# A change to a kernel

A Trainium2 kernel in raw Bass. Each change is traced through the code before it is run; then its result is given, and at the end why.

## The inputs

From the reference program:

~~~python
D_MODEL = 1024
BATCH = 1
SEQ = 512
DEPTH = 1
DEC_BATCH = 8
DEC_SEQ = 4
PAST_LEN = 2048
PAGE_SIZE = 128
HEAD_DIM = 64
D_ATT = D_MODEL
N_ATT_HEADS = D_ATT // HEAD_DIM
D_SSM = D_MODEL
N_SSM_HEADS = D_SSM // HEAD_DIM
N_SSM_GROUPS = 2
D_STATE = 128
CONV_WIDTH = 4
CONV_DIM = D_SSM + 2 * N_SSM_GROUPS * D_STATE
SSD_CHUNK = 128
D_MIX = D_ATT + D_SSM
DILATED_CONFIGS = ((128, 1), (512, 4), (2048, 16))
MAX_WINDOW = 2048
ATT_BLOCK = 128
PEER_HEADS = 8
PEER_NKEYS = 128
PEER_EXPERTS = PEER_NKEYS * PEER_NKEYS
PEER_TOPK = 16
PEER_DKEY = 256
PEER_BLOCK = 128
LN_EPS = 1e-5
RMS_EPS = 1e-5
ALPHA = (2 * DEPTH) ** 0.25
BETA = (8 * DEPTH) ** -0.25
Q_OFF = 0
K_OFF = D_ATT
V_OFF = 2 * D_ATT
Z_OFF = 3 * D_ATT
XBC_OFF = Z_OFF + D_SSM
DT_OFF = XBC_OFF + CONV_DIM
N_IN = DT_OFF + N_SSM_HEADS
kernel_name = 'hybrid_ssd_dilated_peer_step'
~~~

The reference program's inputs, by name, type and shape:

~~~text
x_prompt: float32 [1, 512, 1024]
x_sample: float32 [8, 4, 1024]
cache_k: float32 [1, 8, 2048, 16, 64]
cache_v: float32 [1, 8, 2048, 16, 64]
state_conv: float32 [1, 8, 3, 1536]
state_ssm: float32 [1, 8, 16, 64, 128]
w_in: float32 [1, 1024, 5648]
conv_w: float32 [1, 1536, 4]
conv_b: float32 [1, 1536]
dt_bias: float32 [1, 16]
a_log: float32 [1, 16]
d_skip: float32 [1, 16]
ssm_norm_g: float32 [1, 1024]
w_out: float32 [1, 2048, 1024]
ln1_g: float32 [1, 1024]
ln1_b: float32 [1, 1024]
peer_wq: float32 [1, 1024, 2048]
peer_keys: float32 [1, 2, 128, 128]
peer_u: float32 [1, 16384, 1024]
peer_v: float32 [1, 16384, 1024]
ln2_g: float32 [1, 1024]
ln2_b: float32 [1, 1024]
~~~

## The kernel

This version passes the check below. Parts that the changes do not touch are left out, as marked.

~~~python
import math
from contextlib import ExitStack
import numpy as np
import concourse.bass as bass
from concourse import mybir
F32 = mybir.dt.float32
U32 = mybir.dt.uint32
F32R = mybir.dt.float32r
I32 = mybir.dt.int32
ALU = mybir.AluOpType
ACT = mybir.ActivationFunctionType
AX = mybir.AxisListType
P = 128
D = 1024
DC = D // P
SEQ, NB, NT = 512, 8, 4
NS = NB * NT
TOK = SEQ + NS
HALF = TOK // 2
QT = SEQ // P
TILES = QT + 1
H, E = 16, 64
GR, N = 2, 128
# ... lines 24 to 41 left out
FOLD = P // NS
RING = 8
SLOTS_S = SLOTS // FOLD
def rows(i):
    return P if i < QT else NS
# ... lines 47 to 61 left out
def constants():
# ... lines 63 to 73 left out
    same = (l // NT == i // NT) & (l < NS) & (i < NS)
# ... lines 75 to 77 left out
    cols = {
        "fold": np.tile(np.eye(NS, dtype=np.float32), (FOLD, 1)),
# ... lines 80 to 99 left out
        self.sem, self.base, self.n = sem, 0, 0
# ... lines 101 to 104 left out
    def wait(self, eng):
        eng.wait_ge(self.sem, self.base + self.n)
    def enter(self, i, per):
        self.outer, self.per = self.base + self.n, per
# ... lines 109 to 112 left out
def layer(nc, t):
    ctx = ExitStack()
    with ctx:
        def sem(name):
            return ctx.enter_context(nc.semaphore(name))
# ... lines 118 to 125 left out
        with nc.sbuf_tensor("arena", [P, 206 * KW], F32) as arena:
# ... lines 127 to 133 left out
        def cut(at, *dims):
            n = int(np.prod(dims))
            assert at * KW + n <= 206 * KW, (at, dims)
            return shaped(arena[:, int(at * KW):int(at * KW) + n], dims)
# ... lines 138 to 142 left out
        def const(name):
            at, w = CONST_AT[name]
            return consts[:, at:at + w]
        ident, ones = const("ident"), const("ones")
# ... lines 147 to 149 left out
        mixT = cut(84, 16, TOK)
# ... lines 151 to 174 left out
        dtb, alog, dskip = small(60, H), small(76, H), small(92, H)
# ... lines 176 to 179 left out
        eacs, wend, etot = small(456, H), small(472, H), small(488, H)
# ... lines 181 to 184 left out
        bank = ctx.enter_context(nc.psum_tensor("bank", [P, 8, 512], F32))
# ... lines 186 to 208 left out
        def copy_cache(sp, side, x):
            src, dst = (("cache_k", "o_ks"), ("cache_vall", "o_vsall"))[side]
            cutout = lambda ap, lo: ap.rearrange("b s d -> b (s d)")[:, bass.ds(x * CHUNK + lo, CHUNK)]\
                .rearrange("b (s n) -> s b n", n=PIECE)
            sp.dma_start(cutout(t[dst], 0), cutout(t[src], NT * D)).then_inc(copied, 16)
# ... lines 214 to 232 left out
        def act_project(act):
            for c in range(DC):
                act.wait_ge(x_in[c // 4], 16)
                act.copy(xs[0][:, c, 0:TOK], xraw[:, c]).then_inc(x_hi, 1)
            act.wait_ge(dtw_in, 32)
            act.copy(dtw[0], dtw_raw).then_inc(x_hi, 1)
            def hi(x, s, free):
                act.wait_ge(w_raw[s], x * 16 + 16)
                act.wait_ge(*free)
                act.copy(ws[0][:, s], wraw[:, s]).then_inc(w_hi, 1)
# ... lines 243 to 302 left out
        def dve_project(dve):
# ... lines 304 to 320 left out
            with dve.Fori(0, VG // 2) as x:
                for n in range(2 * TILES):
                    s, i = n // TILES, n % TILES
                    dve.wait_ge(rows_ready, x * 10 + (n + 1))
                    dve.tensor_copy(vz[0:rows(i), i, bass.ds(x * 512 + s * 256, 256)], bank[0:rows(i), 4 + n % 2, 0:2 * P]).then_inc(rows_kept, 1)
        after = {}
# ... lines 327 to 391 left out
        def sp_states(sp):
# ... lines 393 to 397 left out
            sp.wait_ge(rows_kept, 4 * TILES + 2)
# ... lines 399 to 419 left out
        def sp_attend(sp):
            sp.wait_ge(rows_ready, VG * TILES)
# ... lines 422 to 442 left out
            sp.wait_ge(rows_kept, VG * TILES + 2)
# ... lines 444 to 456 left out
        def pool_qdiag0(pool):
            pool.wait_ge(rows_ready, VG * TILES)
# ... lines 459 to 462 left out
        def pe_attend(pe):
            pe.wait_ge(feat_kept, FT + 2)
            pe.wait_ge(rows_kept, VG * TILES + 2)
# ... lines 466 to 565 left out
        def dve_attend(dve):
            def bias(n):
# ... lines 568 to 574 left out
                dve.scalar_tensor_tensor(sst[:, n % 3, 0:k], bank[:, n % 2, 0:k], E ** -0.5, bst[:, h % 2, SEQ - k:SEQ],
                                         ALU.mult, ALU.add).then_inc(s_free, 1)
                dve.wait_ge(s_free, n + 1)
                dve.tensor_reduce(nmax[:, n % 4:n % 4 + 1], sst[:, n % 3, 0:k], AX.X, ALU.max, negate=True).then_inc(max_ready, 1)
            def norm(n):
                k = (n % QT + 1) * P
                dve.wait_ge(exp_done, n + 1)
                dve_chain(dve.reciprocal(rden[:, n % 4:n % 4 + 1], den[:, n % 4:n % 4 + 1]))
                dve_chain.wait(dve)
                dve.tensor_scalar(sst[:, n % 3, 0:k], sst[:, n % 3, 0:k], rden[:, n % 4:n % 4 + 1], None, ALU.mult).then_inc(scaled, 1)
            def place_q(b):
                if b >= 2:
                    dve.wait_ge(k_used, 4 * (b - 1))
                for r in range(2):
                    dve.tensor_copy(by_chunk(qflat[b % 2][E * r:E * r + E], r),
                                    qk[E * r:E * r + E, 0:DC, SEQ + b * NT:SEQ + (b + 1) * NT].rearrange("p (g c) n -> p g c n", g=2)).then_inc(qd_ready, 1)
            def dec_bias(b):
# ... lines 592 to 597 left out
                dve.scalar_tensor_tensor(sdec[:, KEYS:KALL], bank[:, 6, NEWK:NEWK + NS], E ** -0.5, sbias[:, own:own + NS],
                                         ALU.mult, ALU.add).then_inc(d_biased, 1)
                dve.wait_ge(d_biased, b + 1)
                dve.tensor_reduce(dmax, sdec, AX.X, ALU.max, negate=True).then_inc(d_max, 1)
            def dec_norm(b):
# ... lines 603 to 605 left out
                dve.tensor_scalar(sdec, sdec, drec, None, ALU.mult).then_inc(d_scaled, 1)
# ... lines 607 to 637 left out
        def act_attend(act):
# ... lines 639 to 643 left out
            def keep(n):
# ... lines 645 to 648 left out
                act.copy(ptst[:, n % 2, 0:k], bank[:, 2 + n % 2, 0:k]).then_inc(pt_kept, 1)
            def out(h):
                r = slice(E * (h % 2), E * (h % 2) + E)
                act.wait_ge(pv_done, QT * (h + 1))
                act.copy(mixT[r, h // 2, 0:SEQ], bank[r, 4, :]).then_inc(att_kept, 1)
# ... lines 654 to 656 left out
            def dec_kept(b, second):
                act.wait_ge(d_turned, 2 * b + 1 + second)
                if not second:
                    if b:
                        act.wait_ge(d_pv, b)
                    act.copy(ptdec[:, 0:4], bank[:, 7, :].rearrange("p (k n) -> p k n", n=P)).then_inc(d_kept, 1)
                else:
                    act_chain(act.copy(ptdec[:, 4:KB], bank[:, 7, 0:(KB - 4) * P].rearrange("p (k n) -> p k n", n=P)))
                    act.copy(ptnew[0:NS], bank[0:NS, 7, 3 * P:4 * P]).then_inc(d_kept, 1)
            act.wait_ge(ks_turned, 1)
            act.copy(ksam.rearrange("p (b n) -> p b n", b=2), bank[0:NS, 5:7, :]).then_inc(ks_kept, 1)
# ... lines 668 to 681 left out
        class Events:
            def __init__(self, sem, names):
                self.sem, self.counts, n = sem, {}, 0
                for i in range(TILES):
# ... lines 686 to 689 left out
            def count_done(self, i, name, instruction):
                self.seen += 1
                assert self.counts[i, name] == self.seen, (i, name)
                instruction.then_inc(self.sem, 1)
            def wait(self, eng, i, name):
                eng.wait_ge(self.sem, self.counts[i, name])
# ... lines 696 to 710 stand in the diff
        hn_stored = [sem(f"hn_stored{s}") for s in range(2)]
        xtok, btok = cut(10, D), cut(18, GR, N)
        xdt, xw = cut(20, D), cut(24, D)
        hT = cut(28, 2, D)
        yb, yu = cut(36, D), cut(40, D)
        esb, xsb, msb = cut(153, 2, 4, P), cut(157, 2, 4, P), cut(161, 2, 4, P)
        cbs = cut(165, GR, P)
        normg, zs = cut(166, D), cut(170, D)
        yo = cut(174, D)
        h0, hn = cut(179, 2, D), cut(187, 2, D)
        cm = cut(195, GR, NB, NS)
        bm = cut(197, NB, GR * N)
        ssq = stat[:, 0:2]
        rstd = stat[:, 2:4]
        def per_head(v, r, heads=H):
            return v.unsqueeze(2).to_broadcast([r, heads, E])
        def by_head(a, r):
            return a[0:r].rearrange("p (h e) -> p h e", e=E)
        def two_banks(b, r):
            return bank[0:r, b:b + 2, :].rearrange("p b (h e) -> p (b h) e", e=E)
        def sp_ssd(sp):
# ... lines 732 to 747 stand in the diff
            dve_ssd.wait(act, QT, f"hn{b}")
            act.dma_start(t["o_hs"][b], hn[:, b % 2]).then_inc(hn_stored[b % 2], 16)
        def pool_ssd_run(pool):
            pool.wait_ge(d_out, D_DONE)
            pool.wait_ge(att_kept, H)
            pool.wait_ge(dve_chain.sem, after["dA"])
            pool.memset(hT[:, 0], 0.0).then_inc(zeroed, 1)
            for i in range(TILES):
                r, sfx = rows(i), "" if i < QT else "_s"
                if i == QT:
                    pool_ssd.count_done(i, "dam", pool.tensor_tensor(
                        dAm[0:r].rearrange("p (b h) -> p b h", h=H), dA[0:r, i].unsqueeze(1).to_broadcast([r, NB, H]),
                        const("seqrow")[0:r].unsqueeze(2).to_broadcast([r, NB, H]), ALU.mult))
                    for g in range(GR):
                        pool_ssd.count_done(i, f"cmask{g}", pool.tensor_tensor(
                            cm[:, g], xc[:, 10 + g, SEQ:].unsqueeze(1).to_broadcast([P, NB, NS]),
                            const("seqcol").rearrange("p (b n) -> p b n", n=NS), ALU.mult))
                for q in heads4:
                    if q >= 2:
                        pe_ssd.wait(pool, i, f"seg{q - 2}")
                    elif i > 0:
                        pe_ssd.wait(pool, i - 1, f"seg{q + 2}")
# ... lines 770 to 775 stand in the diff
            for i in range(TILES):
                r, sfx, c0 = rows(i), "" if i < QT else "_s", i * P
                def seg(q):
                    pool_ssd.wait(pe, i, f"X{q}")
                    if q >= 2:
                        act_ssd.wait(pe, i, f"E{q - 2}")
                    o = bank[0:r, 4 + q % 2, 0:4 * r].rearrange("p (h n) -> p h n", n=r)
                    pe.matmul(o, ones[0:r, 0:r], xsb[0:r, q % 2, :, 0:r], start=True, stop=False)
                    pe.matmul(o, const("ntri" + sfx)[0:r, 0:r], dA[0:r, i, 4 * q:4 * q + 4].unsqueeze(2).to_broadcast([r, 4, r]),
                              start=False, stop=False)
                    pe_ssd.count_done(i, f"seg{q}", pe.matmul(o, ident[0:r, 0:r],
                                  const("hide" + sfx)[0:r, 0:r].unsqueeze(1).to_broadcast([r, 4, r]), start=False, stop=True))
                def intra(q):
                    dve_ssd.wait(pe, i, f"M{q}")
                    for k in range(4):
                        h = 4 * q + k
# ... lines 792 to 803 stand in the diff
                for c in range(8):
                    pe.transpose(bank[0:r, c // 4, (c % 4) * P:(c % 4 + 1) * P], xc[:, c, c0:c0 + r], ident)
                for g in range(GR):
                    mm = pe.transpose(bank[0:r, 2, g * N:(g + 1) * N], xc[:, 8 + g, c0:c0 + r], ident)
                pe_ssd.count_done(i, "x_turned", mm)
                if i == 0:
                    pe.wait_ge(dve_chain.sem, after["dA"])
                pe.matmul(bank[0:r, 3, 0:H], const("tri" + sfx)[0:r, 0:r], dA[0:r, i], start=True, stop=True)
                end = ones if i < QT else const("same_s")
                mm = pe.matmul(bank[0:r, 3, H:2 * H], end[0:r, 0:r], dA[0:r, i], start=True, stop=True)
                if i == QT:
                    pool_ssd.wait(pe, i, "dam")
                    mm = pe.matmul(bank[:, 3, 2 * H:2 * H + NB * H], ones[0:r, :], dAm[0:r], start=True, stop=True)
                pe_ssd.count_done(i, "sums", mm)
                act_ssd.wait(pe, i, "b_kept")
                for g in range(GR):
                    mm = pe.matmul(bank[0:r, 2, g * r:(g + 1) * r], xc[:, 8 + g, c0:c0 + r], xc[:, 10 + g, c0:c0 + r],
                                   start=True, stop=True)
                pe_ssd.count_done(i, "cb", mm)
# ... lines 823 to 830 stand in the diff
                        pe.wait_ge(zeroed, 5)
                    else:
                        dve_ssd.wait(pe, i - 1, "hn")
                    for g in range(GR):
                        mm = pe.matmul(bank[:, g, :], xc[:, 10 + g, c0:c0 + r], hT[:, i % 2, g * 512:(g + 1) * 512], start=True, stop=True)
                    pe_ssd.count_done(i, "inter", mm)
# ... lines 837 to 839 left out
                seg(3)
                intra(2)
                intra(3)
                if i < QT:
                    act_ssd.wait(pe, i, "E3")
# ... lines 845 to 870 stand in the diff
                    pe_ssd.wait(act, i - 1, "state")
                act_ssd.count_done(i, "x_kept", act.copy(xtok[0:r].rearrange("p (b n) -> p b n", b=2), bank[0:r, 0:2, :]))
                act_ssd.count_done(i, "b_kept", act.copy(btok[0:r], bank[0:r, 2, 0:GR * N].rearrange("p (g n) -> p g n", n=N)))
                pe_ssd.wait(act, i, "sums")
                act_ssd.count_done(i, "eacs", act.activation(eacs[0:r], bank[0:r, 3, 0:H], ACT.Exp))
                if i < QT:
                    act_ssd.count_done(i, "etot", act.activation(etot, bank[:, 3, H:2 * H], ACT.Exp))
                else:
# ... lines 879 to 887 stand in the diff
                    pe_ssd.wait(act, i, f"seg{q}")
                    if q >= 2:
                        dve_ssd.wait(act, i, f"M{q - 2}")
                    act_ssd.count_done(i, f"E{q}", act.activation(
# ... lines 892 to 897 stand in the diff
                for g in range(GR):
                    act_ssd.count_done(i, f"sq{g}", act.activation(yu[0:r, g * 512:(g + 1) * 512], yb[0:r, g * 512:(g + 1) * 512], ACT.Square,
                                                               accum_out=ssq[0:r, g:g + 1]))
                dve_ssd.wait(act, i, "var")
# ... lines 902 to 908 stand in the diff
            for i in range(TILES):
                r = rows(i)
                pe_ssd.wait(dve, i, "sums")
                act_ssd.wait(dve, i, "etot")
                dve_chain(dve.tensor_copy(tmpa[0:r, 0], bank[0:r, 3, 0:H]))
                dve_chain.wait(dve)
                if i:
                    act_ssd.wait(dve, i - 1, "wexp")
                dve_ssd.count_done(i, "wdiff", dve.tensor_tensor(wsum[0:r], bank[0:r, 3, H:2 * H], tmpa[0:r, 0], ALU.subtract))
                act_ssd.wait(dve, i, "x_kept")
                dve_ssd.count_done(i, "xdt", dve.tensor_tensor(by_head(xdt, r), by_head(xtok, r), per_head(dt[0:r, i], r), ALU.mult))
                act_ssd.wait(dve, i, "wexp")
                dve_ssd.wait(dve, i, "xdt")
                dve_ssd.count_done(i, "xw", dve.tensor_tensor(by_head(xw, r), by_head(xdt, r), per_head(wend[0:r], r), ALU.mult))
# ... lines 923 to 926 left out
                act_ssd.wait(dve, i, "cb_kept")
                for q in heads4:
                    act_ssd.wait(dve, i, f"E{q}")
                    if q >= 2:
                        pe_ssd.wait(dve, i, f"y{q - 2}")
                    elif i:
                        pe_ssd.wait(dve, i - 1, f"y{q + 2}")
                    dve_ssd.count_done(i, f"M{q}", dve.tensor_tensor(
                        msb[0:r, q % 2, :, 0:r], esb[0:r, q % 2, :, 0:r], cbs[0:r, q // 2, 0:r].unsqueeze(1).to_broadcast([r, 4, r]), ALU.mult))
                if i < QT:
                    if i == 0:
                        dve.wait_ge(zeroed, 5)
                    else:
                        dve_ssd.wait(dve, i - 1, "hn")
                        pe_ssd.wait(dve, i - 1, "inter")
                    dve_ssd.count_done(i, "hd", dve.tensor_tensor(by_head(hT[:, (i + 1) % 2], P), by_head(hT[:, i % 2], P), per_head(etot, P), ALU.mult))
# ... lines 943 to 949 stand in the diff
                            dve.wait_ge(hn_stored[b % 2], 16 * (b // 2))
                        dve_ssd.count_done(i, f"hd{b}", dve.tensor_tensor(by_head(hn[:, b % 2], P), by_head(h0[:, b % 2], P),
                                                                      per_head(decs[:, b * H:(b + 1) * H], P), ALU.mult))
# ... lines 953 to 969 stand in the diff
                dve_ssd.count_done(i, "u", dve.tensor_tensor(yb[0:r], yb[0:r], zs[0:r], ALU.mult))
                act_ssd.wait(dve, i, "sq1")
                dve_ssd.count_done(i, "var", dve.tensor_scalar(rstd[0:r], ssq[0:r], 1.0 / 512, EPS, ALU.mult, ALU.add))
                act_ssd.wait(dve, i, "root")
                dve_ssd.count_done(i, "rstd", dve.reciprocal(rstd[0:r], rstd[0:r]))
                dve_ssd.wait(dve, i, "rstd")
                if i:
                    act_ssd.wait(dve, i, "out_kept")
                for g in range(GR):
                    c = slice(g * 512, (g + 1) * 512)
                    dve_ssd.count_done(i, f"n{g}", dve.scalar_tensor_tensor(yo[0:r, c], yb[0:r, c], rstd[0:r, g:g + 1], normg[0:r, c], ALU.mult, ALU.mult))
# ... lines 981 to 993 stand in the diff
        def layer_norm(dve, n, i, dst, work, g, b, product, loaded):
            r, s, step = rows(i), n % 2, ln_step
            x, residual = work[0:r, s], loaded()
            step(dve.scalar_tensor_tensor(x.rearrange("p (b n) -> p b n", b=2), residual.rearrange("p (b n) -> p b n", b=2), ALPHA,
                                          product, ALU.mult, ALU.add))
            lnm["sum", n] = step.base + step.n
            step.wait(dve)
            for k in range(2):
                step(dve.bn_stats(bst6[0:r, s, 6 * k:6 * k + 6], x[:, k * 512:(k + 1) * 512]))
            step.wait(dve)
            step(dve.bn_aggr(mv[0:r, s], bst6[0:r, s]))
            step.wait(dve)
            step(dve.tensor_scalar(mv[0:r, s, 1:2], mv[0:r, s, 1:2], EPS, None, ALU.add))
            lnm["var", n] = step.base + step.n
            dve.wait_ge(ln_root, n + 1)
            step(dve.reciprocal(mv[0:r, s, 1:2], mv[0:r, s, 1:2]))
            step.wait(dve)
            step(dve.tensor_scalar(x, x, mv[0:r, s, 0:1], mv[0:r, s, 1:2], ALU.subtract, ALU.mult))
            step.wait(dve)
            step(dve.tensor_tensor(x, x, g[0:r], ALU.mult))
            step.wait(dve)
            step(dve.tensor_tensor(dst, x, b[0:r], ALU.add))
            lnm["out", n] = step.base + step.n
        def act_root(act, n, i):
# ... lines 1018 to 1052 stand in the diff
                if c % 4 == 3:
# ... lines 1054 to 1083 stand in the diff
        QF = 2 * PH
        qT, skT = cut(66, 2, TOK), cut(74, 2, P)
        uraw = [overlay(at, DC, P) for at in (75, 79, 159, 163)]
        us = overlay(84, 4, DC, P, kind=F32R), overlay(50, 4, DC, P, kind=F32R)
        u_in, u_hi, u_lo = [sem(f"u_in{s}") for s in range(4)], sem("u_hi"), sem("u_lo")
        sall = cut(10, TILES, QF, PK)
        skT_in = sem("skT_in")
        q_ready, q_kept, s_ready, s_kept = (sem(n) for n in ("q_ready", "q_kept", "s_ready", "s_kept"))
        sall_zeroed = sem("sall_zeroed")
        def sp_query(sp):
# ... lines 1094 to 1096 left out
            for x in (5, 6, 12, 13, 14, 15):
                copy_cache(sp, 1, x)
# ... lines 1099 to 1102 left out
        def hi_of(act, s, q):
            act.wait_ge(u_in[s], q * 16 + 16)
            act.copy(us[0][:, s], uraw[s]).then_inc(u_hi, 1)
        def pool_query(pool):
            pool.wait_ge(mixed, TILES)
# ... lines 1108 to 1116 left out
        def pe_query(pe):
            pe.wait_ge(h_lo, 2 * TILES)
            pe.wait_ge(skT_in, 16)
            pe.wait_ge(ln_step.sem, lnm["out", QT])
# ... lines 1121 to 1142 left out
        def act_query(act):
            act.sem_inc(q_kept, 2)
            act.wait_ge(mixed, TILES)
            for s in range(4):
                hi_of(act, s, 0)
            with act.Fori(0, QF // 4) as k:
                for s in range(4):
# ... lines 1150 to 1152 left out
                    act.copy(qT[:, s % 2].rearrange("p (h n) -> p h n", h=2), bank[:, 2 * (s % 2):2 * (s % 2) + 2, 0:HALF]).then_inc(q_kept, 1)
                    hi_of(act, s, k + 1)
        def dve_query(dve):
            dve.sem_inc(s_kept, 4)
            dve.wait_ge(sall_zeroed, 1)
            with dve.Fori(0, QF // 4) as k:
                for s in range(4):
# ... lines 1160 to 1163 left out
                    dve.tensor_copy(sall[0:NS, QT, bass.ds(f, 1)].rearrange("p o n -> p (o n)"), bank[0:NS, 5 + 2 * (s % 2), 0:P]).then_inc(s_kept, 1)
# ... lines 1165 to 1205 left out
            def tile(scores, exps, kept):
                step(dve.tensor_copy(sc, scores))
                step.wait(dve)
                top16(lambda f: sc[:, f], PK, lambda f, k: sv[:, f, K8 * k:K8 * k + K8], lambda f, k: su[:, f, K8 * k:K8 * k + K8], QF)
                step.wait(dve)
                step(dve.tensor_copy(si, su))
                v = sv.rearrange("p (h s) k -> p h s k", s=2)
                step(dve.tensor_tensor(cand, v[:, :, 0].unsqueeze(3).to_broadcast([P, PH, TOPK, TOPK]),
                                       v[:, :, 1].unsqueeze(2).to_broadcast([P, PH, TOPK, TOPK]), ALU.add))
                step.wait(dve)
                flat = cand.rearrange("p h a b -> p h (a b)")
                top16(lambda f: flat[:, f], TOPK * TOPK, lambda f, k: cv[:, f, K8 * k:K8 * k + K8],
                      lambda f, k: cu[:, f, K8 * k:K8 * k + K8], PH)
                step.wait(dve)
                step(dve.tensor_scalar(ca, cu, 4, None, ALU.logical_shift_right))
                step(dve.tensor_scalar(cb_, cu, 15, None, ALU.bitwise_and))
                step.wait(dve)
                step(dve.tensor_copy(caf[:, 0], ca))
                step(dve.tensor_copy(caf[:, 1], cb_))
                step(dve.tensor_tensor(cv2, cv, cv[:, :, 0:1].to_broadcast([P, PH, TOPK]), ALU.subtract))
                shifted = step.n
                step.wait(dve)
                if kept is not None:
                    dve.wait_ge(ch_turned, kept)
                iv = si.rearrange("p (h s) k -> p h s k", s=2)
                for side in range(2):
                    step(dve.tensor_tensor(hot, caf[:, side].unsqueeze(3).to_broadcast([P, PH, TOPK, TOPK]),
                                           const("iota")[:, 0:TOPK].unsqueeze(1).unsqueeze(1).to_broadcast([P, PH, TOPK, TOPK]), ALU.is_equal))
                    step.wait(dve)
                    step(dve.tensor_tensor(hot, hot, iv[:, :, side].unsqueeze(2).to_broadcast([P, PH, TOPK, TOPK]), ALU.mult))
                    step.wait(dve)
                    step(dve.tensor_reduce(chosen[:, side].rearrange("p (h k) -> p h k", k=TOPK), hot, AX.X, ALU.add))
                    step.wait(dve)
                dve.wait_ge(gate_exp, exps)
                step(dve.tensor_reduce(hsum, cv2, AX.X, ALU.add))
                step.wait(dve)
                step(dve.reciprocal(hrec, hsum))
                step.wait(dve)
                step(dve.tensor_tensor(chosen[:, 2].rearrange("p (h k) -> p h k", k=TOPK), cv2,
                                       hrec.unsqueeze(2).to_broadcast([P, PH, TOPK]), ALU.mult))
                step.wait(dve)
                return shifted
# ... lines 1248 to 1331 left out
        def act_up(act):
# ... lines 1333 to 1350 left out
            with act.Fori(0, DT) as i:
                block(i + 2, i * PER_TILE + after["shifted"])
                act.wait_ge(ch_turned, i + 2)
                act.copy(slotT[:, :, bass.ds(i * P, P)], bank[:, 6, 0:3 * P].rearrange("p (j n) -> p j n", j=3)).then_inc(ch_kept, 1)
            act.wait_ge(topk.sem, after["sparse"])
            for g in range(FOLD):
                for dst, src in ((rowsS, rows4), (gateS, gate4)):
                    act.dma_start(dst[g * NS:(g + 1) * NS], src[0:NS, g * SLOTS_S:(g + 1) * SLOTS_S]).then_inc(folded, 16)
# ... lines 1359 to 1413 left out
        def dot(dve, r, turn, h, w, j):
            dve.wait_ge(row_in[r], turn * 16 + 16)
            dve.scalar_tensor_tensor(gring[r], gring[r], 1.0, h, ALU.mult, ALU.mult, accum_out=w[:, bass.ds(j, 1)]).then_inc(row_done, 1)
        def weighted_row(dve, r, turn, acc, w, j, g):
            dve.wait_ge(row_in[r], turn * 16 + 16)
            dve.wait_ge(row_done, g)
            dve.scalar_tensor_tensor(acc, gring[r], w[:, bass.ds(j, 1)], acc, ALU.mult, ALU.add).then_inc(row_done, 1)
# ... lines 1421 to 1492 left out
        def act_values(act):
            for s in range(4):
                act.wait_ge(a_stored[s], 16 * (GROUPS + 1))
            def pair(x):
                for j in range(8):
# ... lines 1498 to 1500 left out
                    act.copy(vs[0][:, j], vraw[:, k]).then_inc(v_hi, 1)
                    act.wait_ge(weighted, x * 8 + (j + 9))
                    act.copy(ga[0][:, j], prod[j % 2]).then_inc(ga_hi, 1)
# ... lines 1504 to 1530 left out
        def dve_values(dve):
# ... lines 1532 to 1540 left out
            def pair(x, row):
                for j in range(8):
# ... lines 1543 to 1548 left out
                    dve.tensor_tensor(prod[j % 2].rearrange("p (s n) -> p s n", n=SLAB),
                                      agrp[par][:, k].rearrange("p (s n) -> p s n", n=SLAB),
                                      ggrp[par].rearrange("p (s a n) -> p s a n", a=GRP, n=SLAB)[:, :, k], ALU.mult).then_inc(weighted, 1)
# ... lines 1552 to 1559 left out
            def gate_rows(n, w, gates):
                dve.wait_ge(w_gelu, n)
                dve.tensor_tensor(w, w, gates, ALU.mult).then_inc(w_ready, 1)
# ... lines 1563 to 1580 left out
        def sp_final(sp):
# ... lines 1582 to 1584 left out
            for n, i in enumerate(LAST):
                sp.wait_ge(ln_step.sem, lnm["out", TILES + n])
                s = (TILES + n) % 2
                sp.dma_start(t["o_y"][i * P:i * P + rows(i)], yres[0:rows(i), s]).then_inc(y_stored[s], 16)
# ... lines 1589 to 1595 left out
        def dve_final(dve):
            dve.wait_ge(ln2_in, 32)
            for n, i in enumerate(LAST):
                def loaded(n=n, i=i):
                    if i == DT:
                        dve.wait_ge(row_done, 2 * UROWS)
                    elif i == QT:
                        dve.wait_ge(unfolded, 1)
                    else:
                        dve.wait_ge(vp_done, PK + 8)
                    if n >= 2:
                        dve.wait_ge(y_stored[(TILES + n) % 2], 16 * (n // 2))
                    return h1[0:rows(i), i]
# ... lines 1609 to 1658 left out
            pe_up(pe)
            pe_values(pe)
            pe_final(pe)
        @block.sync
        def _(sp):
            sp_project(sp)
# ... lines 1665 to 1672 stand in the diff
            sp_final(sp)
            sp.wait_ge(stored, stores[0])
def lay_out(a):
    f = {k: np.asarray(v) for k, v in a.items()}
    tok = np.concatenate([f["x_prompt"].reshape(SEQ, D), f["x_sample"].reshape(NS, D)], 0)
    w = f["w_in"][0]
    blocks = lambda m: m.reshape(DC, P, m.shape[1] // P, P).transpose(2, 1, 0, 3)
    qkv_z = np.concatenate([w[:, 4 * D:4 * D + XF * P], w[:, 0:2 * D], w[:, 2 * D:4 * D]], 1)
    across = lambda v: np.broadcast_to(v[None, :], (P, v.shape[0]))
    perseq = lambda m, n: m.transpose(2, 0, 1).reshape(n, P, -1).transpose(1, 0, 2)
    ins = {
# ... lines 1684 to 1686 left out
        "w_in": blocks(qkv_z),
# ... lines 1688 to 1734 left out
~~~

## The check

Each version is built for the chip and then run in the instruction-level simulator with its race detector on. The run must end, and the outputs must be finite and agree with the reference within bounds. A version can fail by a data race, a semaphore race, a deadlock, NaN or inf, wrong values, a read of memory that it has not written, or a refusal by the build. The simulator fills memory that was never written with NaN and refuses most reads of bytes that still belong to an earlier tile.

## Change 1, to the kernel above

~~~diff
--- before.py
+++ after.py
@@ -696,15 +696,15 @@
         heads4 = range(4)
         seqs = range(NB)
         pe_ssd = Events(sem("pe_ssd"), lambda i:
-            ["x_turned", "sums", "cb", "seg0", "seg1"] + (["out_turned"] if i else []) + (["inter"] if i < QT else []) +
-            ["y0", "seg2", "y1", "seg3", "y2", "y3"] + (["state"] if i < QT else [f"state{b}" for b in seqs] + ["last_turned"]))
+            ["x_turned", "sums", "cb", "seg0", "seg1"] + (["out_turned"] if 0 < i < QT else []) + (["inter"] if i < QT else []) +
+            ["y0", "seg2", "y1", "seg3", "y2", "y3"] + (["state"] if i < QT else ["out_turned"] + [f"state{b}" for b in seqs] + ["last_turned"]))
         act_ssd = Events(sem("act_ssd"), lambda i:
-            ["x_kept", "b_kept", "eacs", "etot", "cb_kept"] + (["out_kept"] if i else []) + ["wexp", "E0", "E1", "E2", "E3", "zsilu", "sq0", "sq1", "root"] +
-            (["last_kept"] if i == QT else []))
+            ["x_kept", "b_kept", "eacs", "etot", "cb_kept"] + (["out_kept"] if 0 < i < QT else []) + ["wexp", "E0", "E1", "E2", "E3", "zsilu"] +
+            (["out_kept"] if i == QT else []) + ["sq0", "sq1", "root"] + (["last_kept"] if i == QT else []))
         dve_ssd = Events(sem("dve_ssd"), lambda i:
             ["wdiff", "xdt", "xw"] + (["bmask"] if i == QT else []) + ["M0", "M1", "M2", "M3"] +
-            ([x for b in seqs for x in (f"hd{b}", f"hn{b}")] if i == QT else ["hd", "hn"]) +
-            ["t_inter", "y_add", "xD", "y_full", "u", "var", "rstd", "n0", "n1"])
+            (["xD", "y_add"] + [x for b in seqs for x in (f"hd{b}", f"hn{b}")] + ["t_inter"] if i == QT else ["hd", "hn", "t_inter", "y_add", "xD"]) +
+            ["y_full", "u", "var", "rstd", "n0", "n1"])
         pool_ssd = Events(sem("pool_ssd"), lambda i: (["dam", "cmask0", "cmask1"] if i == QT else []) + ["X0", "X1", "X2", "X3"])
         normg_in = sem("normg_in")
         h0_in = [sem(f"h0_in{s}") for s in range(2)]
@@ -732,16 +732,12 @@
             sp.wait_ge(d_out, D_DONE)
             sp.wait_ge(att_kept, H)
             sp.dma_start(normg, t["ssm_norm_g"]).then_inc(normg_in, 16)
-            for b in seqs:
-                if b >= 2:
-                    pe_ssd.wait(sp, QT, f"state{b - 2}")
-                    dve_ssd.wait(sp, QT, f"hd{b - 2}")
-                sp.dma_start(h0[:, b % 2], t["state_ssm"][b]).then_inc(h0_in[b % 2], 16)
-                if b == 1:
-                    for x in range(11, 16):
-                        copy_cache(sp, 0, x)
-                    for x in range(5):
-                        copy_cache(sp, 1, x)
+            for b in range(2):
+                sp.dma_start(h0[:, b], t["state_ssm"][b]).then_inc(h0_in[b], 16)
+            for x in range(11, 16):
+                copy_cache(sp, 0, x)
+            for x in range(5):
+                copy_cache(sp, 1, x)
             dve_ssd.wait(sp, QT - 1, "hn")
             store(sp, t["o_hp"], hT[:, QT % 2])
         def act_store_states(act, b):
@@ -770,6 +766,24 @@
                     pool_ssd.count_done(i, f"X{q}", pool.tensor_tensor(
                         xsb[0:r, q % 2, :, 0:r], const("tri" + sfx)[0:r, 0:r].unsqueeze(1).to_broadcast([r, 4, r]),
                         dA[0:r, i, 4 * q:4 * q + 4].unsqueeze(2).to_broadcast([r, 4, r]), ALU.mult))
+        def turn_out(pe, n, b0):
+            dve_ssd.wait(pe, n, "n1")
+            for c in range(8):
+                mm = pe.transpose(bank[:, b0 + c // 4, (c % 4) * P:(c % 4) * P + rows(n)], yo[0:rows(n), c * P:(c + 1) * P],
+                                  ident[0:rows(n), 0:rows(n)])
+            return mm
+        def pe_state(pe, b):
+            pe.wait_ge(h0_in[b % 2], 16 * (b // 2 + 1))
+            if b:
+                dve_ssd.wait(pe, QT, f"hn{b - 1}")
+            else:
+                act_ssd.wait(pe, QT, "out_kept")
+                dve_ssd.wait(pe, QT, "y_add")
+            for g in range(GR):
+                pe.matmul(bank[0:NS, 6 + g, :], cm[:, g, b], h0[:, b % 2, g * 512:(g + 1) * 512], start=(b == 0), stop=(b == NB - 1))
+                mm = pe.matmul(bank[:, 4 + g, :], bm[0:NS, b, g * N:(g + 1) * N], xw[0:NS, g * 512:(g + 1) * 512],
+                               start=True, stop=True)
+            pe_ssd.count_done(QT, f"state{b}", mm)
         def pe_ssd_run(pe):
             pe.wait_ge(d_out, D_DONE)
             pe.wait_ge(silu_done, XF + 1)
@@ -792,12 +806,6 @@
                         mm = pe.matmul(bank[0:r, 6 + h // 8, (h % 8) * E:(h % 8 + 1) * E], msb[0:r, q % 2, k, 0:r],
                                        xdt[0:r, h * E:(h + 1) * E], start=True, stop=True)
                     pe_ssd.count_done(i, f"y{q}", mm)
-                def turn_out(n):
-                    dve_ssd.wait(pe, n, "n1")
-                    for c in range(8):
-                        mm = pe.transpose(bank[:, c // 4, (c % 4) * P:(c % 4) * P + rows(n)], yo[0:rows(n), c * P:(c + 1) * P],
-                                          ident[0:rows(n), 0:rows(n)])
-                    return mm
                 if i:
                     dve_ssd.wait(pe, i - 1, "y_add")
                     act_ssd.wait(pe, i - 1, "cb_kept")
@@ -823,8 +831,8 @@
                 seg(0)
                 seg(1)
                 act_ssd.wait(pe, i, "x_kept")
-                if i:
-                    pe_ssd.count_done(i, "out_turned", turn_out(i - 1))
+                if 0 < i < QT:
+                    pe_ssd.count_done(i, "out_turned", turn_out(pe, i - 1, 0))
                     act_ssd.wait(pe, i, "out_kept")
                 if i < QT:
                     if i == 0:
@@ -845,26 +853,14 @@
                     for g in range(GR):
                         mm = pe.matmul(bank[:, 4 + g, :], btok[:, g], xw[:, g * 512:(g + 1) * 512], start=True, stop=True)
                     pe_ssd.count_done(i, "state", mm)
-                else:
-                    act_ssd.wait(pe, i, "E3")
-                    for b in seqs:
-                        pe.wait_ge(h0_in[b % 2], 16 * (b // 2 + 1))
-                        if b:
-                            dve_ssd.wait(pe, i, f"hn{b - 1}")
-                        for g in range(GR):
-                            pe.matmul(bank[0:r, g, :], cm[:, g, b], h0[:, b % 2, g * 512:(g + 1) * 512], start=(b == 0), stop=(b == NB - 1))
-                            mm = pe.matmul(bank[:, 4 + g, :], bm[0:r, b, g * N:(g + 1) * N], xw[0:r, g * 512:(g + 1) * 512],
-                                           start=True, stop=True)
-                        pe_ssd.count_done(i, f"state{b}", mm)
-                    pe_ssd.count_done(i, "last_turned", turn_out(QT))
+        def keep_out(act, i, n, name, b0):
+            act_ssd.count_done(i, name, act.copy(
+                mixT[:, 8:16, n * P:n * P + rows(n)].rearrange("p (b c) n -> p b c n", b=2),
+                bank[:, b0:b0 + 2, :].rearrange("p b (c n) -> p b c n", n=P)[:, :, :, 0:rows(n)]))
         def act_ssd_run(act):
             act.wait_ge(d_out, D_DONE)
             for i in range(TILES):
                 r = rows(i)
-                def keep_out(n, name):
-                    act_ssd.count_done(i, name, act.copy(
-                        mixT[:, 8:16, n * P:n * P + rows(n)].rearrange("p (b c) n -> p b c n", b=2),
-                        bank[:, 0:2, :].rearrange("p b (c n) -> p b c n", n=P)[:, :, :, 0:rows(n)]))
                 pe_ssd.wait(act, i, "x_turned")
                 if i:
                     dve_ssd.wait(act, i - 1, "xD")
@@ -879,9 +875,9 @@
                     act_ssd.count_done(i, "etot", act.activation(decs, bank[:, 3, 2 * H:2 * H + NB * H], ACT.Exp))
                 pe_ssd.wait(act, i, "cb")
                 act_ssd.count_done(i, "cb_kept", act.copy(cbs[0:r, :, 0:r], bank[0:r, 2, 0:GR * r].rearrange("p (g n) -> p g n", n=r)))
-                if i:
+                if 0 < i < QT:
                     pe_ssd.wait(act, i, "out_turned")
-                    keep_out(i - 1, "out_kept")
+                    keep_out(act, i, i - 1, "out_kept", 0)
                 dve_ssd.wait(act, i, "wdiff")
                 act_ssd.count_done(i, "wexp", act.activation(wend[0:r], wsum[0:r], ACT.Exp))
                 for q in heads4:
@@ -892,6 +888,8 @@
                         esb[0:r, q % 2, :, 0:r], bank[0:r, 4 + q % 2, 0:4 * r].rearrange("p (h n) -> p h n", n=r), ACT.Exp))
                 act_ssd.count_done(i, "zsilu", act.activation(zs[0:r], vz[0:r, i, D:2 * D], ACT.Silu))
                 if i == QT:
+                    pe_ssd.wait(act, i, "out_turned")
+                    keep_out(act, i, i - 1, "out_kept", 4)
                     for b in seqs:
                         act_store_states(act, b)
                 dve_ssd.wait(act, i, "u")
@@ -902,7 +900,7 @@
                 act_ssd.count_done(i, "root", act.activation(rstd[0:r], rstd[0:r], ACT.Sqrt))
                 if i == QT:
                     pe_ssd.wait(act, i, "last_turned")
-                    keep_out(QT, "last_kept")
+                    keep_out(act, i, QT, "last_kept", 4)
         def dve_ssd_run(dve):
             dve.wait_ge(normg_in, 16)
             dve.wait_ge(consts_in, 96)
@@ -943,7 +941,18 @@
                     pe_ssd.wait(dve, i, "state")
                     dve_ssd.wait(dve, i, "hd")
                     dve_ssd.count_done(i, "hn", dve.tensor_tensor(by_head(hT[:, (i + 1) % 2], P), by_head(hT[:, (i + 1) % 2], P), two_banks(4, P), ALU.add))
-                else:
+                def skip():
+                    dve_ssd.count_done(i, "xD", dve.tensor_tensor(by_head(yu, r), by_head(xtok, r), per_head(dskip[0:r], r), ALU.mult))
+                def inter(b0):
+                    dve_ssd.count_done(i, "t_inter", dve.tensor_tensor(by_head(yb, r), two_banks(b0, r), per_head(eacs[0:r], r), ALU.mult))
+                    dve_ssd.wait(dve, i, "t_inter")
+                if i:
+                    act_ssd.wait(dve, i - 1, "sq1")
+                if i == QT:
+                    skip()
+                    dve_ssd.wait(dve, i, "xD")
+                    pe_ssd.wait(dve, i, "y3")
+                    dve_ssd.count_done(i, "y_add", dve.tensor_tensor(by_head(yu, r), by_head(yu, r), two_banks(6, r), ALU.add))
                     for b in seqs:
                         dve.wait_ge(h0_in[b % 2], 16 * (b // 2 + 1))
                         if b >= 2:
@@ -953,17 +962,14 @@
                         pe_ssd.wait(dve, i, f"state{b}")
                         dve_ssd.wait(dve, i, f"hd{b}")
                         dve_ssd.count_done(i, f"hn{b}", dve.tensor_tensor(by_head(hn[:, b % 2], P), by_head(hn[:, b % 2], P), two_banks(4, P), ALU.add))
-                pe_ssd.wait(dve, i, "inter" if i < QT else f"state{NB - 1}")
-                if i:
-                    act_ssd.wait(dve, i - 1, "sq1")
-                dve_ssd.count_done(i, "t_inter", dve.tensor_tensor(by_head(yb, r), two_banks(0, r), per_head(eacs[0:r], r), ALU.mult))
-                dve_ssd.wait(dve, i, "t_inter")
-                pe_ssd.wait(dve, i, "y3")
-                dve_ssd.count_done(i, "y_add", dve.tensor_tensor(by_head(yb, r), by_head(yb, r), two_banks(6, r), ALU.add))
-                if i:
-                    act_ssd.wait(dve, i - 1, "sq1")
-                dve_ssd.count_done(i, "xD", dve.tensor_tensor(by_head(yu, r), by_head(xtok, r), per_head(dskip[0:r], r), ALU.mult))
-                dve_ssd.wait(dve, i, "xD")
+                    inter(6)
+                else:
+                    pe_ssd.wait(dve, i, "inter")
+                    inter(0)
+                    pe_ssd.wait(dve, i, "y3")
+                    dve_ssd.count_done(i, "y_add", dve.tensor_tensor(by_head(yb, r), by_head(yb, r), two_banks(6, r), ALU.add))
+                    skip()
+                    dve_ssd.wait(dve, i, "xD")
                 dve_ssd.count_done(i, "y_full", dve.tensor_tensor(yb[0:r], yb[0:r], yu[0:r], ALU.add))
                 dve_ssd.wait(dve, i, "y_full")
                 act_ssd.wait(dve, i, "zsilu")
@@ -981,13 +987,16 @@
         def sp_dump5(sp):
             for s in range(2):
                 sp.wait_ge(hn_stored[s], 16 * (NB // 2))
-        wout = cut(10, 16, D)
+        wring = cut(44, 8, D)
+        fsb = cut(14, D)
         h1 = cut(186, TILES, D)
         hh = overlay(169, DC, TOK, kind=F32R), overlay(142, DC, TOK, kind=F32R)
         xres, lng, lnb, hpre = cut(118, 2, D), cut(126, D), cut(130, D), cut(134, 2, D)
         bst6, mv = small(784, 2, 12), small(808, 2, 2)
         LN = 8
-        wout_in, ln_in, xres_in = [sem(f"wout_in{g}") for g in range(4)], sem("ln_in"), [sem(f"xres_in{s}") for s in range(2)]
+        w_in, w_used = [sem(f"wout_in{g}") for g in range(8)], sem("w_used")
+        ln_in, xres_in, fold_in = sem("ln_in"), [sem(f"xres_in{s}") for s in range(2)], sem("fold_in")
+        ORDER = (0, 1, 2, QT, 3)
         mixed, ln_step, ln_root = sem("mixed"), Steps(sem("ln_step")), sem("ln_root")
         h_turned, h_hi, h_lo = sem("h_turned"), sem("h_hi"), sem("h_lo")
         lnm = {}
@@ -1018,35 +1027,107 @@
             act.wait_ge(ln_step.sem, lnm["var", n])
             act.activation(mv[0:rows(i), n % 2, 1:2], mv[0:rows(i), n % 2, 1:2], ACT.Sqrt).then_inc(ln_root, 1)
         def sp_out(sp):
-            act_ssd.wait(sp, QT, "last_kept")
-            for g in range(4):
-                sp.dma_start(wout[:, 4 * g:4 * g + 4], t["w_out"][:, 4 * g:4 * g + 4]).then_inc(wout_in[g], 16)
+            act_ssd.wait(sp, QT - 1, "zsilu")
+            def weights(v):
+                u = v - 8
+                if u == 15:
+                    sp.wait_ge(mixed, 2)
+                elif u >= 0:
+                    sp.wait_ge(w_used, u + 1 if u < 15 else 15 + 4 * ((u - 16) // 4 + 1))
+                sp.dma_start(wring[:, v % 8], t["w_out"][:, v % 16]).then_inc(w_in[v % 8], 16)
+            def residual(n):
+                i = ORDER[n]
+                if n >= 2:
+                    sp.wait_ge(ln_step.sem, lnm["sum", n - 2])
+                sp.dma_start(xres[0:rows(i), n % 2], t["x"][i * P:i * P + rows(i)]).then_inc(xres_in[n % 2], 16)
+            for v in range(8):
+                weights(v)
+            pe_ssd.wait(sp, QT, "cb")
+            pool_ssd.wait(sp, QT, "cmask1")
             sp.dma_start(lng, t["ln1_g"]).then_inc(ln_in, 16)
             sp.dma_start(lnb, t["ln1_b"]).then_inc(ln_in, 16)
-            for i in range(TILES):
-                if i >= 2:
-                    sp.wait_ge(ln_step.sem, lnm["sum", i - 2])
-                sp.dma_start(xres[0:rows(i), i % 2], t["x"][i * P:i * P + rows(i)]).then_inc(xres_in[i % 2], 16)
-                copy_cache(sp, 1, 7 + i)
+            residual(0)
+            residual(1)
+            for c in range(16):
+                weights(c + 8)
+                b = c - 2 + 2
+                if 2 <= b < NB:
+                    pe_ssd.wait(sp, QT, f"state{b - 2}")
+                    dve_ssd.wait(sp, QT, f"hd{b - 2}")
+                    sp.dma_start(h0[:, b % 2], t["state_ssm"][b]).then_inc(h0_in[b % 2], 16)
+                if c % 3 == 2:
+                    copy_cache(sp, 1, 7 + c // 3)
+            residual(2)
+            residual(3)
+            for c in range(24, 48):
+                weights(c)
+            residual(4)
         def pe_out(pe):
-            act_ssd.wait(pe, QT, "last_kept")
-            for i in range(TILES):
-                if i >= 2:
-                    pe.wait_ge(ln_step.sem, lnm["sum", i - 2])
+            def use(v):
+                pe.wait_ge(w_in[v % 8], 16 * (v // 8 + 1))
+                return wring[:, v % 8]
+            def tile(i, c, w):
                 for half in range(2):
-                    for c in range(16):
-                        if i == 0 and half == 0 and c % 4 == 0:
-                            pe.wait_ge(wout_in[c // 4], 16)
-                        mm = pe.matmul(bank[0:rows(i), 2 * (i % 2) + half, :], mixT[:, c, i * P:i * P + rows(i)],
-                                       wout[:, c, half * 512:(half + 1) * 512], start=(c == 0), stop=(c == 15))
-                mm.then_inc(mixed, 1)
-                if i:
-                    turn_h(pe, i - 1)
-            turn_h(pe, QT)
-        def turn_h(pe, i):
-            pe.wait_ge(ln_step.sem, lnm["out", i])
-            if i:
-                pe.wait_ge(h_lo, 2 * i)
+                    mm = pe.matmul(bank[:, 2 * (i % 2) + half, :], mixT[:, c, i * P:(i + 1) * P], w[:, half * 512:(half + 1) * 512],
+                                   start=(c == 0), stop=(c == 15))
+                return mm
+            for c in range(16):
+                if c == 8:
+                    act_ssd.wait(pe, 2, "out_kept")
+                w = use(c)
+                for i in range(2):
+                    mm = tile(i, c, w)
+                    if c == 15:
+                        mm.then_inc(mixed, 1)
+                if c < 15:
+                    mm.then_inc(w_used, 1)
+                if c == 1:
+                    pe_ssd.count_done(QT, "out_turned", turn_out(pe, QT - 1, 4))
+                if 2 <= c < 2 + NB:
+                    pe_state(pe, c - 2)
+                if c == 14:
+                    pe_ssd.count_done(QT, "last_turned", turn_out(pe, QT, 4))
+            for c in range(16):
+                if c == 0:
+                    pe.wait_ge(ln_step.sem, lnm["sum", 0])
+                if c == 8:
+                    act_ssd.wait(pe, 3, "out_kept")
+                mm = tile(2, c, use(16 + c))
+                if c == 15:
+                    mm.then_inc(mixed, 1)
+                if c % 4 == 3:
+                    if c == 3:
+                        act_ssd.wait(pe, QT, "last_kept")
+                    for half in range(2):
+                        for j in range(4):
+                            mm = pe.matmul(bank[32 * j:32 * j + 32, 6 + half, :], mixT[:, c - 3 + j, SEQ:],
+                                           wring[:, (c - 3 + j) % 8, half * 512:(half + 1) * 512], start=(c == 3), stop=(c == 15))
+                    mm.then_inc(w_used, 4)
+                if c == 6:
+                    turn_h(pe, 0)
+                if c == 10:
+                    turn_h(pe, 1)
+            for c in range(16):
+                if c == 0:
+                    pe.wait_ge(ln_step.sem, lnm["sum", 1])
+                    act_ssd.wait(pe, QT, "out_kept")
+                if c == 2:
+                    pe.wait_ge(fold_in, 1)
+                    for half in range(2):
+                        mm = pe.matmul(bank[0:NS, 6 + half, :], const("fold"), fsb[:, half * 512:(half + 1) * 512], start=True, stop=True)
+                    mm.then_inc(mixed, 1)
+                mm = tile(3, c, use(32 + c))
+                mm.then_inc(mixed, 1) if c == 15 else mm.then_inc(w_used, 1)
+                if c == 7:
+                    turn_h(pe, 2)
+                if c == 13:
+                    turn_h(pe, 3)
+            turn_h(pe, 4)
+        def turn_h(pe, n):
+            i = ORDER[n]
+            pe.wait_ge(ln_step.sem, lnm["out", n])
+            if n:
+                pe.wait_ge(h_lo, 2 * n)
             for c in range(DC):
                 mm = pe.transpose(bank[:, 4 + c // 4, (c % 4) * P:(c % 4) * P + rows(i)], h1[0:rows(i), i, c * P:(c + 1) * P],
                                   ident[0:rows(i), 0:rows(i)])
@@ -1054,30 +1135,44 @@
                     mm.then_inc(h_turned, 1)
         def turned_h(i, k):
             return bank[:, 4 + k, :].rearrange("p (c n) -> p c n", n=P)[:, :, 0:rows(i)]
-        def low_h(dve, i):
+        def low_h(dve, n):
+            i = ORDER[n]
             for k in range(2):
-                dve.wait_ge(h_hi, 2 * i + k + 1)
+                dve.wait_ge(h_hi, 2 * n + k + 1)
                 hi, lo = (x[:, 4 * k:4 * k + 4, i * P:i * P + rows(i)] for x in hh)
                 dve.tensor_tensor(lo, turned_h(i, k), hi.bitcast(F32), ALU.subtract).then_inc(h_lo, 1)
         def dve_out(dve):
             dve.wait_ge(ln_in, 32)
             act_ssd.wait(dve, QT, "last_kept")
-            for i in range(TILES):
-                def loaded(i=i):
-                    dve.wait_ge(xres_in[i % 2], 16 * (i // 2 + 1))
-                    dve.wait_ge(mixed, i + 1)
-                    return xres[0:rows(i), i % 2]
-                layer_norm(dve, i, i, h1[0:rows(i), i], hpre, lng, lnb, bank[0:rows(i), 2 * (i % 2):2 * (i % 2) + 2, :], loaded)
-                if i:
-                    low_h(dve, i - 1)
-            low_h(dve, QT)
+            for s in range(2):
+                dve.wait_ge(hn_stored[s], 16 * (NB // 2))
+            def norm(n):
+                i = ORDER[n]
+                def loaded():
+                    dve.wait_ge(xres_in[n % 2], 16 * (n // 2 + 1))
+                    dve.wait_ge(mixed, n + 1)
+                    return xres[0:rows(i), n % 2]
+                b0 = 6 if i == QT else 2 * (i % 2)
+                layer_norm(dve, n, i, h1[0:rows(i), i], hpre, lng, lnb, bank[0:rows(i), b0:b0 + 2, :], loaded)
+            norm(0)
+            norm(1)
+            low_h(dve, 0)
+            low_h(dve, 1)
+            norm(2)
+            norm(3)
+            low_h(dve, 2)
+            low_h(dve, 3)
+            norm(4)
+            low_h(dve, 4)
         def act_out(act):
-            for i in range(TILES):
-                act_root(act, i, i)
+            for n, i in enumerate(ORDER):
+                if n == 2:
+                    act.wait_ge(w_used, 15 + 16)
+                    act.copy(fsb.rearrange("p (b n) -> p b n", b=2), bank[:, 6:8, :]).then_inc(fold_in, 1)
+                act_root(act, n, i)
                 for k in range(2):
-                    act.wait_ge(h_turned, 2 * i + k + 1)
+                    act.wait_ge(h_turned, 2 * n + k + 1)
                     act.copy(hh[0][:, 4 * k:4 * k + 4, i * P:i * P + rows(i)], turned_h(i, k)).then_inc(h_hi, 1)
-            act.wait_ge(ln_step.sem, lnm["out", QT])
             for g in range(1, FOLD):
                 act.dma_start(h1[g * NS:(g + 1) * NS, QT], h1[0:NS, QT]).then_inc(h_folded, 16)
         h_folded = sem("h_folded")
@@ -1665,8 +1760,8 @@
             sp_states(sp)
             sp_attend(sp)
             sp_ssd(sp)
+            sp_out(sp)
             sp_dump5(sp)
-            sp_out(sp)
             sp_query(sp)
             sp_up(sp)
             sp_values(sp)
~~~

### Trace

1. Hunks in order.
 - Event lists: at QT, `out_turned`, `out_kept`, `xD`, `y_add` and `t_inter` move.
 - `sp_ssd`: only h0 loads 0 and 1 stay. Loads 2 to 7 go to `sp_out`.
 - New `turn_out(pe, n, b0)` and `pe_state` (banks 4-5, and 6-7 for the decode inter product). `keep_out` takes a bank base.
 - `pe_ssd_run`, `act_ssd_run`, `dve_ssd_run`: the QT tail is split off. DVE computes skip and `y_add` in `yu` before the state loop, then `inter(6)`.
 - `wring = cut(44, 8, D)` replaces `wout = cut(10, 16, D)`; `fsb = cut(14, D)`; semaphores `w_in`, `w_used`, `fold_in`; `ORDER`.
 - `sp_out`, `pe_out`, `turn_h`, `low_h`, `dve_out`, `act_out` are rewritten around the ring. `sp_out` now runs before `sp_dump5`, and `sp_query` follows.

2. Event order on PE at QT. `pe_ssd_run` ends with y3. `pe_out` then counts `out_turned` at c=1, state0 to state7 at c=2..9, and `last_turned` at c=14. The list reads `["out_turned"] + state{b} + ["last_turned"]`. ACT runs E3, zsilu, out_kept, sq0, sq1, root, last_kept, which matches. DVE at QT runs M3, xD, y_add, hd/hn pairs, t_inter, y_full, which matches. No assertion fires.

3. Do banks 0-3 still have QT readers when PE starts tiles 0 and 1? Bank 0-1 readers end at `x_kept`, on which PE waits. Banks 2 and 3 are read by cb_kept, eacs, etot and the DVE `wdiff`. PE's `dve_ssd.wait(pe, i, "M3")` follows cb_kept, xw and wdiff on DVE, and M waits on the E events after the ACT reads. Closed by `intra(3)`.

4. Banks 4-5 at c=1. seg2 and seg3 were read by E2 and E3, and M3 implies both. `pe_state(0)` waits on `out_kept`, so bank 4-5 transposes are read first, and `y_add` frees banks 6-7. For b>0, `hn{b - 1}` frees 4-5. The banks 6-7 group opens at b=0 and closes at b=7; no other start falls in those banks. `inter(6)` comes after the wait on state7. `last_turned` waits on n1, after hn7. Sound.

5. `yu` and `yb` at QT. `skip()` writes yu after `sq1` of tile 3; `y_full` reads it after y_add; the ACT Square writes it only after `u`. DVE `n0` waits on out_kept of QT, so yo is not overwritten under `turn_out`. The xtok read precedes any new writer.

6. Ring counts. First pass: v=8..22 wait on w_used 1..15, which PE increments after c=0..14. v=23 has u=15 and waits on mixed 2, given by tiles 0 and 1 at c=15. Second pass: PE adds 4 at c=3, 7, 11, 15, reaching 31. v=24 waits for 19, v=31 for 15+4*2=23, v=39 (u=31) for 31. Third pass: u=32..35 wait for 35 (after c=3), u=36..39 for 39 (after c=7). v=47 is thus loaded into slot 7 after c=7. No slot is rewritten early inside the ring.

7. Can SP and PE block each other? For b=2, SP issues v=10 at w_used 3 (PE c=2), then waits on state0, done in that same c=2 trip. h0 load 2 is ready for `pe_state(2)` at c=4. b=7 follows state5, done at c=7. `residual(2)` and `residual(3)` wait on sums 0 and 1, which need mixed 1 and 2. DVE enters `norm(0)` after last_kept, reachable at c=14. No cycle.

8. Fold group. Four 32-partition outputs at 0, 32, 64, 96 in banks 6-7 each start at c=3; they lie in separate quadrants, and the Trainium skill on PSUM makes a start clear only the bank in the quadrants written. ACT copies after w_used 31, and PE waits on fold_in before overwriting. All four matmul positions stay within legal starts. The mixed order (tiles 0, 1, 2, QT, 3) matches ORDER. turn_h(1) at c=10 needs h_lo 2, given by `low_h(dve, 0)` after norm(1), which needs only mixed 2. Closed.

9. What lies under wring at its first load? Addresses are in KiB: `mixT = cut(84, 16, TOK)` takes 34816 B, so it ends at 118, where xres begins. One row of D is 4 KiB, so wring spans 44 to 76. `vz` holds five tiles of 8 KiB; its placement is left out, though the wait `act_ssd.wait(sp, QT - 1, "zsilu")` fits tiles 0-3 at 44..76. fsb at 14..18 lies between xtok (10..14) and btok (18..19). lng, lnb and xres at 118..134 wait on cb and cmask1, after the QT reads of xc, so a placement of xc there would be covered.

10. What lies over wring at its end? The old wout ended at 10+64 = 74. The following phase has `skT = cut(74, 2, P)` at 74..75 and `uraw` at 75, 79, 159, 163. Slot 7 of wring is 72..76. So skT lies wholly inside slot 7, and uraw[0] (75..79) shares its last KiB. Old placement put both just past wout, so they needed no wait for the output product; the new ring is 2 KiB longer at that end.

11. Is there a wait between? SP issues v=47 once w_used reaches 39, and `residual(4)` waits only on sum 2, which follows tile 2. `sp_dump5` waits on hn_stored, already complete. SP then enters `sp_query`. PE still has c=8..15 of tile 3; at c=15 it reads slot 7. Nothing printed on SP waits for mixed 5. `act_query` and `pool_query` do wait on mixed, but they cannot hold SP's first loads into skT and uraw. The opening lines of `sp_query` are left out, so a wait there cannot be excluded; none was needed with the old layout, and the diff adds none.

12. Would queue order help? No: the load of skT also writes bytes v=47 writes on the same queue. The skill's DMA page says two DMAs through one engine are not ordered in their writes, and PE's later read at c=15 has no edge to the skT load anyway.

13. Later overlaps: sall (10..50) is first written after mixed 5, which covers fsb and the low slots. h1 (186..206) over hn is covered by the hn_stored waits in `dve_out`. The h0 and yo bytes under hh[0] are last read before last_kept.

14. Weighing: event counts, banks and ring counts close. The one open place is wring slot 7 against skT and uraw[0], written by SP with no printed order after PE's last read at c=15. It would be met as a race between the DMA write and the matmul read (or the weight load). The forecast is a data race, the remaining doubt being the unseen opening of `sp_query`.

Verdict before the run: it fails with a data race (chance of passing: 25 in 100).

### Result

The version failed with a data race.

~~~text
RaceCondition: Single-core race (core 0)
WRITE(arena) without proper synchronization with prior op WRITE(arena) that updates wout_in7 to 96, but this WRITE only waited on wout_in7 >= 80. Both are SDMA packets (numbered per (queue, engine) ring, over the whole run, in the order their producers registered them): prior is packets on HWDGE queue of SP (qSPDynamicHW) engines 0,1,2,3,4,5,6,7,8,9,10,11,12,13,14,15 (#263 on engine 0); current is packets on HWDGE queue of SP (qSPDynamicHW) engines 0,1,2,3,4,5,6,7,8,9,10,11,12,13,14,15 (#265 on engine 0): same ring (engine 0), but no packet from #263 up to (not including) #265 carries DMB or W [cut]
Prior Instruction I-13367 :  SP DMACopy wait:S[w_used]>=39 out=[dt.float32@arena_set+18432:[[52736, 128], [1, 1024]]] in=[dt.float32@w_out_set+15360:[[16384, 128], [1, 1024]]] queue=qSPDynamicHW mode=Copy oob_is_err=True cce_op=AluOpType.bypass single_packet=False ant_dge_precooked=True  update:S[wout_in7]+=16
Current Instruction I-13372 :  SP DMACopy wait:S[hn_stored1]>=64 out=[dt.float32@arena_set+18944:[[52736, 128], [1, 256]]] in=[dt.float32@peer_keys_set:[[256, 128], [1, 256]]] queue=qSPDynamicHW mode=Copy oob_is_err=True cce_op=AluOpType.bypass single_packet=False ant_dge_precooked=True  update:S[skT_in]+=16
~~~

## Trying a fix

Steps 10 to 12 found it. Prior I-13367 is v=47 into slot 7 (18432, 72 KiB; `wout_in7` to 96); current I-13372 loads `skT` (18944, 74 KiB) from `peer_keys`. A wait for `mixed` 5 also guards `uraw[0]` and PE's read. The message is cut after "DMB or W".

~~~diff
--- before.py
+++ after.py
@@ -1063,4 +1063,5 @@
                 weights(c)
             residual(4)
+            sp.wait_ge(mixed, TILES)
         def pe_out(pe):
             def use(v):
~~~

The fifth `mixed` comes from tile 3 at c=15, which waited for `w_in[7]` at 96. Load v=47 and PE's last ring read therefore precede every load of `sp_query`. All ring loads and `residual(4)` are issued before the new wait, and PE needs nothing later from SP to reach it, so no cycle appears. The other consumers already wait for `mixed`. What remains is a fault in unseen lines or later phases that the early stop hid. Chance of passing: 84 in 100.

The patched version passed the check.

The run confirms that a wait for the last product orders the loads of `sp_query` after the ring's last write and read; no chip ran it. The patch cures the fault but leaves the overlap of addresses in place. The wait also holds SP transfers that do not touch slot 7: the cache copies of `sp_query` now wait for tile 3. The lines that load `skT` and `uraw` are left out; the message shows the `skT` load on SP's queue, while that of `uraw[0]` is taken to be in `sp_query` too. Moving the last slot to free bytes away from `skT` and `uraw[0]` would be another cure.

## Why change 1 failed

The deciding rule is from the Trainium skill's DMA page: two writes on one queue are not ordered by the queue, so where they share bytes the issuing engine must wait, directly or through another engine's count, until the first has completed. Before the change, `wout` ended where `skT` began, so disjoint addresses protected both loads without a wait. A chip could be harmed: keys or weights may be lost, and PE may read keys as weights (not run).

The trace in hindsight. The forecast of a data race was right. Step 10 decided it, and step 12 named the order that is missing between the two SP writes.

Step 8 is false in "which needs only mixed 2": `norm(1)` also waits for `ln_root` 2, and ACT gives that only after `h_turned` 2, from `turn_h(pe, 0)` at c=6. No cycle follows.

Step 14 expected "a race between the DMA write and the matmul read"; the reported pair is write against write, as step 12 had described.

Step 11 left open the unseen opening of `sp_query`; the message settles that nothing there ordered the `skT` load after v=47. Step 9's placement of `vz` was a guess and stays unprinted.

To carry over. When a buffer is replaced by one with another base or length, compare its whole new range with the buffers that the phases around it cut there. Where they share bytes, find a chain of waits that puts the last write and the last read of the old bytes before the first write of the new ones.
